# A change to a kernel

A Trainium2 kernel in raw Bass. Each change is traced through the code before it is run; then its result is given, and at the end why.

## The inputs

From the reference program:

~~~python
D_MODEL = 2048
BATCH = 1
SEQ = 256
DEPTH = 1
SSM_WIDTH = D_MODEL // 2
SSM_GROUP = 16
SSM_GROUPS = SSM_WIDTH // SSM_GROUP
SSM_STATE = 64
ATTN_WIDTH = D_MODEL - SSM_WIDTH
HEAD_DIM = 128
N_HEADS = ATTN_WIDTH // HEAD_DIM
DILATED_BRANCHES = ((128, 1), (512, 4), (2048, 16))
FFN_HIDDEN = ((8 * D_MODEL + 3 * 256 - 1) // (3 * 256)) * 256
IN_PROJ_WIDTH = SSM_WIDTH + 3 * ATTN_WIDTH
N_MOD = 6
DT_MIN = 1e-3
DT_MAX = 1e-1
NORM_EPS = 1e-6
MASK_VALUE = -1e30
DEPTH_2 = 2
GRID_W = 64
CTX_LEN = 256
ROPE_THETA = 10000.0
Q_BLOCK = 128
LN_EPS = 1e-6
RMS_EPS = 1e-6
A_HEADS = 8
A_Q_LORA = 768
A_KV_LORA = 512
A_NOPE = 128
A_ROPE = 64
A_V = 128
A_SCALE = (A_NOPE + A_ROPE) ** -0.5
B_HEADS = 8
B_KV_HEADS = 2
B_GROUP = B_HEADS // B_KV_HEADS
B_HEAD_DIM = 128
B_SCALE = B_HEAD_DIM ** -0.5
A_WIDTH = A_HEADS * A_V
B_WIDTH = B_HEADS * B_HEAD_DIM
ATTN_WIDTH_2 = A_WIDTH + B_WIDTH
C_EXPAND = 2
C_WIDTH = C_EXPAND * D_MODEL
C_GROUPS = 16
N_EVEN = (DEPTH_2 + 1) // 2
def setup_inputs(seed=0):
    out = dict(first_inputs(seed))
    for name, value in second_inputs(seed + 1).items():
        if name != "x":
            out[name + "_2"] = value
    return out
def setup_inputs(seed=0):
    import zlib
    import numpy as np
    out = dict(_drawn_inputs(seed))
    spreads = {}
    factors = {'norm1_w': 8.0,
     'ssm_a_re': 64.0,
     'ssm_a_im': 64.0,
     'ssm_log_dt': 64.0,
     'ssm_b_re': 64.0,
     'ssm_b_im': 64.0,
     'ssm_c_re': 64.0,
     'ssm_c_im': 64.0,
     'q_norm_w': 8.0,
     'k_norm_w': 8.0,
     'norm2_w': 8.0,
     'ctx_2': 8.0,
     'c_ctx_2': 5.682,
     'ada_b_2': 8.0,
     'ln_b_2': 4.135,
     'w_in_attn_2': 3.416,
     'wq_b_2': 8.0,
     'q_lora_norm_2': 8.0,
     'kv_lora_norm_2': 8.0,
     'wkv_b_2': 5.081,
     'q_norm_b_2': 24.734,
     'k_norm_b_2': 26.119,
     'w_out_attn_2': 3.517}
    for name, (base, spread) in spreads.items():
        noise = np.random.default_rng([zlib.crc32(name.encode()), seed]).standard_normal(out[name].shape)
        drawn = base * np.exp(spread * noise) if base else spread * noise
        out[name] = __import__('jax').numpy.asarray(drawn.astype(out[name].dtype))
    for name, factor in factors.items():
        out[name] = (out[name] * factor).astype(out[name].dtype)
    return out
~~~

## The kernel

This version passes the check below. Parts that the changes do not touch are left out, as marked.

~~~python
from contextlib import ExitStack
import numpy as np
import concourse.bass as bass
from concourse import mybir
P = 128
D = 2048
S = 256
TT = S // P
KT = D // P
CW = 512
F32 = mybir.dt.float32
F32R = mybir.dt.float32r
# ... lines 13 to 39 left out
COLS = {}
_o = 0
for _n, _w in (("c", 16), ("c2", 16), ("cctx", 16), ("n1", 16), ("n2", 16), ("bada", 96), ("bada2", 96), ("qn", 1),
               ("kn", 1), ("ssmd", 8), ("ql", 6), ("kvl", 4), ("are", 32), ("aim", 32), ("ldt", 32), ("slope", 8)):
    COLS[_n] = slice(_o, _o + _w)
    _o += _w
NCOLS = _o
def at(n, per=0, i=None):
    return n if i is None else i * per + n
class Chain:
    def __init__(self, eng, sem):
        self.eng, self.sem, self.n, self.i, self.lo, self.per, self.n0 = eng, sem, 0, None, 0, 0, 0
# ... lines 52 to 54 left out
    def wait(self):
        if self.i is None:
# ... lines 57 to 60 left out
        self.i, self.lo, self.per, self.n0 = i, lo, per, self.n
# ... lines 62 to 65 left out
def program(nc, dram, out):
    ctx = ExitStack()
    sem_names = {}
    def sem(name):
        if name not in sem_names:
            sem_names[name] = ctx.enter_context(nc.semaphore(name))
        return sem_names[name]
# ... lines 73 to 80 left out
    araw = sb(ctx, "araw", [P, 4, 2, CW])
    condz = sb(ctx, "cond_windows", [P, 2, KT, 35])
    sel = sb(ctx, "select", [P, 2, 8])
    powers = sb(ctx, "powers", [P, 2, CW])
# ... lines 85 to 92 left out
    ones = sb(ctx, "ones", [P, P])
    cols = sb(ctx, "cols", [P, NCOLS])
    cond = sb(ctx, "cond", [P, 48])
    modc = sb(ctx, "modc", [P, 192])
    modx = sb(ctx, "modx", [P, 32])
# ... lines 98 to 104 left out
    psum = ctx.enter_context(nc.psum_tensor("psum", [P, 8, CW], F32))
# ... lines 106 to 123 left out
    s_acc, s_red, s_mod = sem("ada_ops"), sem("ada_reduced"), sem("mod_ready")
    s_slot = [sem(f"ada_slot_landed{j}") for j in range(8)]
    s_zc, s_aused, s_condz, s_sel = sem("cond_windows_zero"), sem("ada_round_used"), sem("cond_windows_ready"), sem("select_ready")
# ... lines 127 to 131 left out
    def load(sp, u, src, w=CW, per=0, i=None):
        kn = src.shape[1]
        if i is not None or u >= RING:
            sp.wait_ge(s_lo, at(u - RING + 1, per, i))
        sp.dma_start(raw[:, u % RING, 0:kn, 0:w], src).then_inc(s_raw[u % RING], 16)
    def high(act, u, w=CW, kn=2, per=0, i=None):
        act.wait_ge(s_raw[u % RING], 16 * (u // RING + 1) + (16 if u >= U_AIN + UPC else 0))
        if i is not None or u >= SPLITS:
            act.wait_ge(s_mm, at(u - SPLITS + 1, per, i))
        nc.scalar.copy(whi[:, u % SPLITS, 0:kn, 0:w], raw[:, u % RING, 0:kn, 0:w]).then_inc(s_hi, 1)
    def low(dve, u, w=CW, kn=2, per=0, i=None):
        dve.wait_ge(s_hi, at(u + 1, per, i))
        if i is not None or u >= SPLITS:
# ... lines 145 to 147 left out
    def multiply(pe, u, tiles, kt, last_kt, w=CW, kn=2, per=0, i=None, first_kt=0):
# ... lines 149 to 158 left out
    def multiply_turned(pe, u, kt, bank):
        pe.wait_ge(s_lo, u + 1)
        for k in range(2):
            for f in range(4):
                o = psum[:, bank + f // 2, f % 2 * S:(f % 2 + 1) * S]
                h, lw = (w[:, u % SPLITS, k, f * P:(f + 1) * P] for w in (whi, wlo))
                nc.tensor.matmul(o, h, hh[:, kt + k], start=(kt + k == 0 and f % 2 == 0), stop=False)
                nc.tensor.matmul(o, lw, hh[:, kt + k], start=False, stop=False)
                ins = nc.tensor.matmul(o, h, hl[:, kt + k], start=False, stop=(kt + k == KT - 1 and f % 2 == 1))
# ... lines 168 to 196 stand in the diff
            n = r // 8
            st = next(k for k, (p0, np_, v) in enumerate(PE_SETS) if p0 <= n < p0 + np_)
            p0, np_, vectors = PE_SETS[st]
            if r == 8 * p0:
                if st == 0:
                    pe.wait_ge(s_condz, 4)
                elif SET_BANKS[st][0] == SET_BANKS[st - 1][1]:
                    pe.wait_ge(s_mcol, st)
                else:
# ... lines 206 to 212 stand in the diff
                    kt, g = (2 * r + e) % 16, 2 * half + e
                    ins = nc.tensor.matmul(psum[32 * g:32 * g + 32, SET_BANKS[st][0]],
                                           condz[:, vectors - 1, kt, 3 - pi:35 - pi],
                                           slot(2 * r + e)[0][:, half * CW:(half + 1) * CW], start=(pi == 0 and kt < 2),
                                           stop=(pi == np_ - 1 and kt >= 14), tile_position=(0, 32 * g))
            ins.then_inc(s_aused, 1)
    def set_rounds(st):
        return 8 * (PE_SETS[st][0] + PE_SETS[st][1])
    def set_row_act(act, st):
        act.wait_ge(s_aused, set_rounds(st))
# ... lines 223 to 225 left out
    def set_turn_pe(pe, st):
# ... lines 227 to 230 left out
        np_, vectors = PE_SETS[st][1:]
# ... lines 232 to 235 left out
                ins = nc.tensor.matmul(o[:, 4 * half + j], arow[:, j * P:(j + 1) * P], sel[:, half, 0:n],
                                       start=True, stop=True)
        ins.then_inc(s_atr, 1)
    def set_store_dve(dve, st):
        p0, np_, vectors = PE_SETS[st]
        c0, n = 8 * PE_PAIRS[p0], 8 * np_
# ... lines 242 to 251 stand in the diff
        elif q < 36:
# ... lines 253 to 298 stand in the diff
        for t in range(TT):
            for c in range(4):
                ch(nc.vector.bn_stats(stat[:, t, c], src[:, t, c * CW:(c + 1) * CW]))
        norm_rest_dve(dve, ch, k, src, xn, rms)
    def norm_rest_dve(dve, ch, k, src, xn, rms, beside=None):
# ... lines 304 to 318 left out
        for cs in (slice(0, CW), slice(CW, D)):
            for t in range(TT):
                if rms:
                    ins = nc.vector.tensor_scalar(xn[:, t, cs], src[:, t, cs], rstd[:, t], None, ALU.mult)
                else:
                    ins = nc.vector.tensor_scalar(xn[:, t, cs], src[:, t, cs], mv[:, t, 0:1], rstd[:, t],
# ... lines 325 to 363 left out
    def gate_dve(dve, k, col0, diag, r0=0, r1=4):
        for r in range(r0, r1):
# ... lines 366 to 368 left out
            for j in range(4):
                c = col0 + 4 * r + j
                ins = nc.vector.tensor_scalar(diag[:, r % 2, j * P:(j + 1) * P], ident[:], modc[:, c:c + 1], None,
                                              ALU.mult)
            ins.then_inc(s_diag, 1)
    def gate_pe(pe, k, diag, bank=6, r0=0, r1=4):
        for r in range(r0, r1):
# ... lines 376 to 379 left out
            nc.tensor.matmul(psum[:, bank], ones[:], diag[:, r % 2], start=True, stop=True).then_inc(s_grow, 1)
# ... lines 381 to 385 left out
    arawf = araw[:].rearrange("p a b c -> p (a b c)")
# ... lines 387 to 394 left out
    powf = powers[:].rearrange("p a b -> p (a b)")
# ... lines 396 to 401 left out
    ct = [v.rearrange("p (r g d c) -> p r g d c", r=2, g=16, d=4) for v in (xf, arawf)]
# ... lines 403 to 409 left out
    count = xf[:, 512:1024].rearrange("p (t s) -> p t s", t=TT)
# ... lines 411 to 427 left out
    s_mh, s_ones = sem("minus_half"), sem("ones")
# ... lines 429 to 434 left out
    def ssm_params_dve(dve, ch):
# ... lines 436 to 439 left out
        are, aim = cols[:, COLS["are"]], cols[:, COLS["aim"]]
# ... lines 441 to 536 left out
    def ssm_params_act(act):
        act.wait_ge(s_const, 16)
        nc.scalar.activation(small[0], cols[:, COLS["ldt"]], ACT.Exp).then_inc(s_fun, 1)
# ... lines 540 to 589 left out
    def skip_act(act):
        for i in range(4):
            for pp in range(4):
                ins = nc.scalar.copy(d4[32 * i:32 * i + 32, pp::4], cols[32 * pp:32 * pp + 32, COLS["ssmd"]])
# ... lines 594 to 608 left out
    def u4_part(copy, b, pp):
        for i in range(4):
            src = psum[32 * pp:32 * pp + 32, 4:6].rearrange("p b (f m i) -> p b f m i", f=2, i=4)[:, :, :, :, i]
            ins = copy(u4(b)[32 * i:32 * i + 32, :, pp::4], src)
# ... lines 613 to 740 left out
    def a1_turn_pe(pe, h, i=None):
# ... lines 742 to 744 left out
        if i is not None or h >= 1:
# ... lines 746 to 750 left out
    def a1_qkT_act(act, h, i=None):
        act.wait_ge(s_qc, 1)
        act.wait_ge(s_qkt, at(h + 1, 1, i))
        if i is not None or h >= 1:
            act.wait_ge(s_sc, at(h, 1, i))
        nc.scalar.activation(qkT[:, 0], psum[:, 2, 0:S], ACT.Copy, scale=qcol[:, 0:1])
        nc.scalar.activation(qkT[:, 1], psum[:, 2, S:2 * S], ACT.Copy, scale=cols[:, COLS["kn"]]).then_inc(s_qkT, 1)
    def a1_scores_pe(pe, h, i=None):
        pe.wait_ge(s_qkT, at(h + 1, 1, i))
        if i is not None or h >= 1:
# ... lines 761 to 765 left out
    def a1_max_dve(dve, ch, h, i=None):
        dve.wait_ge(s_sc, at(h + 1, 1, i))
        if i is not None or h >= 1:
            dve.wait_ge(s_pt, at(h, 1, i))
        sl = cols[:, bass.ds(at(COLS["slope"].start + h, 1, i), 1)]
# ... lines 771 to 776 left out
    def a1_exp_act(act, h, i=None):
        act.wait_ge(s_mx, at(h + 1, 1, i))
        for t in range(TT):
            ins = nc.scalar.activation(prob[:, t], prob[:, t], ACT.Exp, bias=neg[:, t:t + 1])
        ins.then_inc(s_ex, 1)
    def a1_prob_dve(dve, ch, h, i=None):
        dve.wait_ge(s_ex, at(h + 1, 1, i))
        ch(nc.vector.tensor_tensor(prob, prob, count, ALU.mult))
# ... lines 785 to 788 left out
    def a1_pturn_pe(pe, h, i=None):
# ... lines 790 to 792 left out
        if i is not None or h >= 1:
            pe.wait_ge(s_pT, at(h, 1, i))
        for kt in range(2):
# ... lines 796 to 799 left out
    def a1_pT_act(act, h, i=None):
        act.wait_ge(s_pt, at(h + 1, 1, i))
        if i is not None or h >= 1:
            act.wait_ge(s_pv, at(h, 1, i))
        nc.scalar.copy(probT, psum[:, 0].rearrange("p (k s) -> p k s", k=2)).then_inc(s_pT, 1)
    def a1_pv_pe(pe, h, i=None):
        pe.wait_ge(s_pT, at(h + 1, 1, i))
        if i is not None or h >= 1:
# ... lines 808 to 868 left out
    def glu_dve(dve):
        for n in range(5):
            if n < 4:
                dve.wait_ge(s_gt, n + 1)
                v = yT[:, 2 * n:2 * n + 2]
                nc.vector.tensor_tensor(v, v, psum[:, 4 + n % 2].rearrange("p (a b) -> p a b", a=2),
                                        ALU.mult).then_inc(s_gy, 1)
            if n >= 1:
# ... lines 877 to 883 stand in the diff
                load(sp, u0 + j, w_rows(w, 2 * order[j % UPC], 2)[:, :, bass.ds(at(c0 + (j // UPC) * CW, 2 * CW, i), CW)],
                     per=2 * UPC, i=i)
        if peel:
            step(None)
        for i in range(int(peel), steps):
            step(i)
    def pairs_act(act, u0, steps, evac, beside=None):
        def step(i, first=False, beside=None):
            for j in range(2 * UPC):
                if evac and j % UPC == 3 and not (first and j == 3):
# ... lines 894 to 897 left out
        step(None, True)
        if beside:
            step(1)
            step(2, beside=beside)
        for i in range(3 if beside else 1, steps):
            step(i)
        if evac:
            evac(act, 2 * steps - 1, 0, None)
    def pairs_dve(dve, u0, steps, evac=None, ch=None, ch_per=0, before_last=None):
        def step(i, first=False):
            for j in range(2 * UPC):
                if evac and j % UPC == 3 and not (first and j == 3):
                    evac(dve, j // UPC - 1, 2, i)
                if first and u0 == U_OUT and j < 7:
                    continue
                g = 7 if u0 == U_OUT else 6
                if i is None and j in (g, g + 1):
                    gate_dve(dve, 0 if u0 == U_OUT else 2, 32 if u0 == U_OUT else 128, diag, j - g + 2, j - g + 3)
                low(dve, u0 + j, per=2 * UPC, i=i)
        step(None, True)
        for i in range(1, steps):
            step(i)
# ... lines 920 to 923 left out
    def pairs_pe(pe, u0, steps, s_ev, b0=0, beside=None):
        def step(i, first=False, beside=None):
            for j in range(2 * UPC):
                c = j // UPC
                if j % UPC == 0 and not first:
# ... lines 929 to 932 left out
        step(None, True)
        if beside:
            step(1)
            step(2, beside=beside)
        for i in range(3 if beside else 1, steps):
            step(i)
# ... lines 939 to 946 left out
    def in_load(sp, n):
        c = IN_ORDER[n // UPC]
        load(sp, U_IN + n, w_rows(dram["w_in"][0], 2 * (n % UPC), 2)[:, :, c * CW:(c + 1) * CW])
# ... lines 950 to 956 left out
    def glu_load(sp, n):
        c, j = n // 4, n % 4
        load(sp, U_GLU + n, w_rows(dram["ssm_w_glu"][0], 2 * j, 2)[:, :, c * CW:(c + 1) * CW])
    def in_sp(sp):
        for n in range(8 * UPC):
# ... lines 962 to 965 left out
            if n == 48:
                sp.wait_ge(s_y, 1)
                sp.dma_start(dist, dram["dist"].rearrange("(t p) s -> p t s", p=P)).then_inc(s_dist, 16)
                sp.dma_start(count, dram["count"].rearrange("(t p) s -> p t s", p=P)).then_inc(s_dist, 16)
# ... lines 970 to 972 left out
        slots_sp(sp, 64, 72)
        for n in range(3, 8):
            glu_load(sp, n)
        slots_sp(sp, 72, 104)
# ... lines 977 to 1152 left out
    def in_dve(dve, ch):
        for n in range(44):
            if n < 8:
                turn_dve(dve, 0, h32, mscale, modc[:, 0:16], n, n + 1)
# ... lines 1157 to 1227 left out
    def out_sp(sp):
        for n in range(4 * UPC):
            load(sp, U_OUT + n, w_rows(dram["w_out"][0], 2 * (n % UPC), 2)[:, :, (n // UPC) * CW:(n // UPC + 1) * CW])
            if n == 3:
                sp.wait_ge(s_pr, 8)
                sp.dma_start(x[:], dram["x"][0].rearrange("(t p) n -> p t n", p=P)).then_inc(s_x, 16)
            if n < 28:
                slots_sp(sp, 104 + 2 * n, 106 + 2 * n)
    def out_pe(pe):
        for n in range(4 * UPC):
# ... lines 1238 to 1245 left out
            if n in (4, 5, 7, 8):
                r = (4, 5, 7, 8).index(n)
# ... lines 1248 to 1255 left out
    def out_act(act):
        for n in range(7, 4 * UPC):
            if n in (7, 8, 10, 11):
                r = (7, 8, 10, 11).index(n)
# ... lines 1260 to 1264 left out
    def gated(dve, ch, c, per, i, u0, dst, src, scale, s_ev, row, mixed_tmp, b0=0):
# ... lines 1266 to 1273 left out
        nc.vector.scalar_tensor_tensor(out=dst[:, :, cs], in0=src[:, :, cs], scalar=scale, in1=mixed_tmp,
                                       op0=ALU.mult, op1=ALU.add).then_inc(s_ev, 1)
        dve.wait_ge(s_ev, at(c + 1, per, i))
        for t in range(TT):
            ch(nc.vector.bn_stats(stat[:, t, at(c, per, i)], dst[:, t, cs]))
# ... lines 1279 to 1285 left out
    ffn_slots = sb(f2, "ffn_slots", [P, 4, 2 * CW])
# ... lines 1287 to 1291 left out
    lng = sb(f, "lng", [P, D])
# ... lines 1293 to 1295 left out
    ADA24 = (0, 2, 5, 7, 9, 11, 13, 15)
    BANK = (0, 4, 0, 4)
    class Hidden:
        def __init__(self, name, u0, wg, wu, wd, gcol, ucol, steps, fourier):
            self.u0, self.wg, self.wu, self.wd, self.gcol, self.ucol = u0, wg, wu, wd, gcol, ucol
            self.steps, self.fourier = steps, fourier
# ... lines 1302 to 1308 left out
        def used(self, c, j):
            return (self.u0 + j + 1) if isinstance(c, int) and c == 0 else c * 24 + (self.u0 - 8 + j + 1)
    def hidden_sp(sp, H, c, q=None, perq=0, lo=0):
        n = 24 if not isinstance(c, int) or c > 0 else 16
        before = (c - 1) * CW if isinstance(c, int) else sp.snap((c - 1) * CW)
        for j in range(n):
            if j < 16:
                w, col = ((H.wg, H.gcol), (H.wu, H.ucol))[j // 8]
                src = w_rows(w, 2 * (j % 8), 2)[:, :, bass.ds(before + (CW + col), CW)]
            else:
                jj = j - 16
                rows = H.wd.rearrange("(k p) n -> k p n", p=P)[bass.ds(4 * (c - 1) + 2 * (jj % 2), 2)]
                src = rows.rearrange("k p n -> p k n")[:, :, (jj // 2) * CW:(jj // 2 + 1) * CW]
            load(sp, src=src, **H.unit(c, j))
            if not H.fourier and c == 0 and j == 15:
                sp.wait_ge(s_oev, 4)
# ... lines 1325 to 1338 stand in the diff
        sp.dma_start(dft[:, :, 0:129], table[:, :, 0:129]).then_inc(s_dft, 16)
        sp.dma_start(dft[:, :, 129:256], table[:, :, 257:384]).then_inc(s_dft, 16)
        sp.dma_start(dft2[:], dram["dft2"].rearrange("(t p) n -> p t n", p=P)).then_inc(s_dft, 16)
        sp.dma_start(lng[:], dram["ln_g_2"][1].partition_broadcast(P)).then_inc(s_rows, 16)
        sp.dma_start(lnb[:], dram["ln_b_2"][1].partition_broadcast(P)).then_inc(s_rows, 16)
    def hidden_end_sp(sp, H):
        c = H.steps
        for jj in range(8):
            src = w_rows(H.wd, 4 * (c - 1) + 2 * (jj % 2), 2)[:, :, (jj // 2) * CW:(jj // 2 + 1) * CW]
            load(sp, H.u0 + 24 * c - 8 + jj, src)
    def hidden_high_act(act, H, c, r):
        act.wait_ge(H.a, c)
        if r == 0:
            act.wait_ge(s_mm, H.used(c, -1))
        nc.scalar.copy(hidh[:, 2 * r:2 * r + 2], hid4[:, 2 * r:2 * r + 2]).then_inc(H.h, 1)
    def hidden_low_dve(dve, H, c, r):
        dve.wait_ge(H.h, c * 2 + (r - 1))
        if r == 0:
            dve.wait_ge(s_mm, H.used(c, -1))
        nc.vector.tensor_tensor(hidl[:, 2 * r:2 * r + 2], hid4[:, 2 * r:2 * r + 2],
                                hidh[:, 2 * r:2 * r + 2].bitcast(F32), ALU.subtract).then_inc(H.l, 1)
    def hidden_silu_act(act, H, c):
        act.wait_ge(s_mm, H.used(c, 7))
# ... lines 1362 to 1376 left out
    def hidden_act(act, H, c):
        first = isinstance(c, int) and c == 0
        if first:
            turn_act(act, 4 if H.fourier else 1, h32, hh, 0, 4)
            high(act, **H.unit(c, 4))
        for j in range(4 if first else 0, 16 if first else 24):
            if not first:
                for r in range(2):
                    if j == PARTS_AT[H.fourier][r]:
# ... lines 1386 to 1388 left out
            if not H.fourier and c == 9:
                if j == 2:
                    set_row_act(act, 3)
                if j in (14, 16, 20, 22):
                    r = (14, 16, 20, 22).index(j)
                    gate_act(act, 1, row2, 7, r, r + 1)
            if not H.fourier and c == 10 and j in range(6, 21, 2):
                turn_act(act, 2, h32, ch_h, j // 2 - 3, j // 2 - 2)
            if H.fourier and c == 6 and j in (14, 16, 20, 22):
                r = (14, 16, 20, 22).index(j)
                gate_act(act, 3, row2, 7, r, r + 1)
            if H.fourier and j == 23:
                hidden_store_act(act, H, c)
            if not first or j > 4:
                high(act, **H.unit(c, j))
            if first and 5 <= j < 9:
                turn_act(act, 4 if H.fourier else 1, h32, hh, j - 1, j)
        if H.fourier and first:
            hidden_store_act(act, H, c)
    def hidden_end_act(act, H):
# ... lines 1409 to 1411 left out
        for jj in range(8):
            high(act, H.u0 + 24 * c - 8 + jj)
    def hidden_up_dve(dve, H, c):
        dve.wait_ge(s_mm, H.used(c, 15))
        later = not isinstance(c, int) or c >= 1
        if H.fourier:
# ... lines 1418 to 1444 left out
    def hidden_add_dve(dve, H, c, n):
        dve.wait_ge(s_mm, H.used(c, 17 + 2 * n))
        o = xacc[:, :, n * CW:(n + 1) * CW]
        nc.vector.tensor_tensor(o, o, psum[:, BANK[n]:BANK[n] + 2], ALU.add).then_inc(H.dv, 1)
    def first_turn_dve(dve, H, r0, r1):
        if H.fourier:
            turn_dve(dve, 4, h32, mscale, modc[:, 144:160], r0, r1)
        else:
            turn_dve(dve, 1, h32, mscale, modc[:, 48:64], r0, r1)
    def hidden_dve(dve, H, c, q=None, perq=0, lo=0):
        first, second = (isinstance(c, int) and c == v for v in (0, 1))
        n = 16 if first else 24
        if first:
            first_turn_dve(dve, H, 0, 3)
            if H.fourier:
                low(dve, H.u0 + 3)
            first_turn_dve(dve, H, 3, 4)
        for j in range(4 if first else 0, n):
            if not first:
                for r in range(2):
                    if j == PARTS_AT[H.fourier][r]:
                        hidden_low_dve(dve, H, c, r)
                if second and j == 3 and not H.fourier:
                    hidden_up_dve(dve, H, 0)
                if not second and j in (1, 3):
                    hidden_add_dve(dve, H, c - 1, 2 + j // 2)
                if H.fourier and j == 7:
                    hidden_product_dve(dve, H, c - 1)
                if j == 19:
                    hidden_up_dve(dve, H, c)
# ... lines 1475 to 1480 stand in the diff
                        gate_dve(dve, 1, 80, diag, 2 + (j - 15) // 2, 3 + (j - 15) // 2)
                    if j in (18, 19):
                        ctx_stats_dve(dve, chd[0], j - 18)
                    if j == 21:
                        ctx_norm_dve(dve, chd[0])
                if H.fourier and c == 6:
# ... lines 1487 to 1490 left out
                if not H.fourier and c == 10 and j in range(4, 19, 2):
                    turn_dve(dve, 2, h32, mscalex, modx[:, 0:16], j // 2 - 2, j // 2 - 1, (7, 7))
                if second and j == 21:
                    dve.wait_ge(s_zero, 3 if H.fourier else 1)
                if j in (21, 23):
                    hidden_add_dve(dve, H, c, (j - 21) // 2)
# ... lines 1497 to 1506 stand in the diff
            ada_store(dve, q)
    def hidden_end_dve(dve, ch, H):
        c = H.steps
        for n in (2, 3):
            hidden_add_dve(dve, H, c - 1, n)
# ... lines 1512 to 1514 left out
        for jj in range(8):
            low(dve, H.u0 + 24 * c - 8 + jj)
            if jj in (5, 7):
                hidden_tail_dve(dve, ch, H, (jj - 5) // 2)
# ... lines 1519 to 1535 left out
    def last_norm_dve(dve, ch):
# ... lines 1537 to 1541 left out
        for t in range(TT):
            ch(nc.vector.scalar_tensor_tensor(out=x[:, t], in0=x[:, t], scalar=mv[:, t, 0:1], in1=lng[:],
# ... lines 1544 to 1576 left out
    def hidden_down_pe(pe, H, c, jj, unit):
        n = jj // 2
        if jj < 2:
            pe.wait_ge(H.l, c * 2 - 1 + jj)
        if jj == 0:
# ... lines 1582 to 1585 left out
        if jj == 2 and (not isinstance(c, int) or c >= 2):
            pe.wait_ge(H.dv, c * 4 - 4)
        if jj in (4, 6):
            pe.wait_ge(H.dv, c * 4 + (n - 5))
        multiply(pe, tiles=[(hidh, hidl, t, BANK[n] + t) for t in range(TT)], kt=2 * (jj % 2), last_kt=3, **unit)
    def hidden_pe(pe, H, c, q=None, perq=0, lo=0):
        first = isinstance(c, int) and c == 0
        later = not isinstance(c, int) or c >= 2
        k, kn = (4, 5) if H.fourier else (1, 1)
        if first:
            turn_pe(pe, k, xn, kn, 0, 4)
        for j in range(16 if first else 24):
            if first and j < 8:
                pe.wait_ge(s_hl, 8 * k + j + 1)
            if j == 0 and not first:
# ... lines 1601 to 1603 left out
            if j == 8 and not first:
                pe.wait_ge(H.a, c * 1)
            if j < 16:
                multiply_turned(pe, H.unit(c, j)["u"], 2 * (j % 8), 2 * (j // 8))
                if first and j < 4:
                    turn_pe(pe, k, xn, kn, j + 4, j + 5)
            else:
                hidden_down_pe(pe, H, c, j - 16, H.unit(c, j))
            if not first:
                if H.fourier and j == 3:
# ... lines 1614 to 1625 stand in the diff
            if H.fourier and c == 6 and j in (11, 13, 17, 19):
                r = (11, 13, 17, 19).index(j)
# ... lines 1628 to 1634 stand in the diff
    def hidden_end_pe(pe, H):
        c = H.steps
        if H.fourier:
            hidden_dft2_pe(pe, H, c - 1)
        for jj in range(8):
            hidden_down_pe(pe, H, c, jj, {"u": H.u0 + 24 * c - 8 + jj})
    ffn = Hidden("ffn", U_FFN, dram["w_ffn_gate"][0], dram["w_ffn_up"][0], dram["w_ffn_down"][0], 0, 0, FFN_CH, False)
    fou = Hidden("fourier", U_FOU, dram["w_in_fourier_2"][0], dram["w_in_fourier_2"][0], dram["w_out_fourier_2"][0],
                 4096, 0, FCH, True)
    def ffn_steps(eng, step):
        for c, q in enumerate((None, 20, 22, 32, 34, 36, 38, 40, 42, None, None)):
            step(c, q, 0, 0)
    def fourier_steps(eng, step):
# ... lines 1648 to 1653 stand in the diff
    kvb = sb(g2, "kvb", [P, 4, 512])
    qb = sb(g2, "qb", [P, TT, 1024])
    g1 = ExitStack()
    ch_h = sb(g1, "ctxh", [P, KT, S], F32R)
    ch_l = sb(g1, "ctxl", [P, KT, S], F32R)
    g1.close()
# ... lines 1660 to 1678 left out
    kbT = powers
# ... lines 1680 to 1683 left out
    prob2 = arawf[:, 0:1024].rearrange("p (t s) -> p t s", t=TT)
    pT2 = arawf[:, 1024:2048].rearrange("p (k s) -> p k s", k=4)
    junk2 = arawf[:, 0:1024]
    rtmp = arawf[:, 2048:3072]
    diag2 = rtmp.rearrange("p (r n) -> p r n", r=2)
    kpe = arawf[:, 3584:3712].rearrange("p (t n) -> p t n", t=TT)
    rope_a = arawf[:, 3712:3968].rearrange("p (t n) -> p t n", t=TT)
# ... lines 1691 to 1709 left out
    def ctx_norm_dve(dve, ch):
        ch(nc.vector.tensor_scalar(mscalex[:], modx[:, 16:32], 1.0, None, ALU.add))
# ... lines 1712 to 1717 left out
    def ctx_load(sp, k):
        c, w = CTX[k // UPC]
        load(sp, U_CTX + k, w_rows(dram["w_in_attn_2"][0], 2 * (k % UPC), 2)[:, :, c:c + w], w)
# ... lines 1721 to 1773 left out
    def ctx_dve(dve, ch):
# ... lines 1775 to 1779 left out
        for k in range(-8, 3 * UPC):
# ... lines 1781 to 1784 left out
            if k == 4:
                ch(nc.vector.tensor_scalar(mscale[:], modc[:, 112:128], 1.0, None, ALU.add))
                norm_rest_dve(dve, ch, 3, x, xn, False)
            if 11 <= k < 19:
                turn_dve(dve, 3, h32, mscale, modc[:, 96:112], k - 11, k - 10)
            low(dve, U_CTX + k, CTX[k // UPC][1] if k >= 0 else CW)
    AIN = ((0, 512, 0), (512, 320, 2), (768, 512, 4), (2368, 512, 0), (1344, 512, 2), (1856, 512, 4))
    def ain_sp(sp):
        w = dram["w_in_attn_2"][0]
# ... lines 1794 to 1820 left out
    def ain_act(act):
        for a in range(6 * UPC):
            if a == 3:
                ctx_evac(act, 2)
            elif a % UPC == 3:
# ... lines 1826 to 1828 left out
            if a in (28, 29, 30, 36, 37, 38, 39):
                z_turn_act(act, (28, 29, 30, 36, 37, 38, 39).index(a))
# ... lines 1831 to 1894 left out
    def rope(ch, v, heads, n, table, tmp, done=None):
# ... lines 1896 to 1905 left out
        ins = V.tensor_tensor(v, v, t, ALU.add)
        ch(ins)
        ch.wait()
        if done is not None:
            V.tensor_copy(st6[:, 0, 0:1], st6[:, 0, 1:2]).then_inc(done, 1)
    def ain_dve(dve, ch):
        for a in range(6 * UPC):
# ... lines 1913 to 1916 left out
            if a in (29, 31, 32, 37, 38, 39, 40):
                z_turn_dve(dve, (29, 31, 32, 37, 38, 39, 40).index(a))
# ... lines 1919 to 1926 left out
    def ain_pe(pe):
        pe.wait_ge(s_hl, 32)
        for a in range(6 * UPC):
# ... lines 1930 to 1933 left out
            if a in (24, 25, 26, 32, 33, 34, 35):
                z_turn_pe(pe, (24, 25, 26, 32, 33, 34, 35).index(a))
# ... lines 1936 to 1939 left out
    def z_turn_pe(pe, r):
# ... lines 1941 to 1947 left out
        for j in range(4):
            if r < 3:
                src = cq[:, j % 2, (2 * r + j // 2) * P:(2 * r + j // 2 + 1) * P]
            else:
                src = ckv[:, j, (r - 3) * P:(r - 2) * P]
            ins = nc.tensor.transpose(psum[:, 6 + r % 2, j * P:(j + 1) * P], src, ident[:])
        ins.then_inc(s_zt, 1)
    def z_turn_act(act, r):
        act.wait_ge(s_zt, r + 1)
        if r < 3:
            for j in range(2):
                c = COLS["ql"].start + 2 * r + j
                ins = nc.scalar.activation(cqTh[:, 2 * r + j], psum[:, 6 + r % 2, j * S:(j + 1) * S], ACT.Copy,
                                           scale=cols[:, c:c + 1])
        else:
            c = COLS["kvl"].start + r - 3
            ins = nc.scalar.activation(ckvTh[:, r - 3], psum[:, 6 + r % 2], ACT.Copy, scale=cols[:, c:c + 1])
        ins.then_inc(s_zh, 1)
    def z_turn_dve(dve, r):
        dve.wait_ge(s_zh, r + 1)
        for j in range(2 if r < 3 else 1):
            if r < 3:
                c, i0, o, h = (COLS["ql"].start + 2 * r + j, psum[:, 6 + r % 2, j * S:(j + 1) * S],
                               cqTl[:, 2 * r + j], cqTh[:, 2 * r + j])
            else:
                c, i0, o, h = COLS["kvl"].start + r - 3, psum[:, 6 + r % 2], ckvTl[:, r - 3], ckvTh[:, r - 3]
            ins = nc.vector.scalar_tensor_tensor(out=o, in0=i0, scalar=cols[:, c:c + 1], in1=h.bitcast(F32),
# ... lines 1975 to 2000 left out
    def pair_load(sp, i, s):
        kn, w = pair_unit(s)
        if s < 6:
            src = w_rows(dram["wq_b_2"][0], s, 1)[:, :, 384 * i:384 * i + 384]
        elif s in (8, 9):
            src = w_rows(dram["wkv_b_2"][0], 2 * (s - 8), 2)[:, :, 512 * i:512 * i + 512]
        else:
            c = 2880 + CW * GATE_COLS[i]
            src = w_rows(dram["w_in_attn_2"][0], 2 * gate_unit(s), 2)[:, :, c:c + CW]
        load(sp, U_PAIR + 16 * i + s, src, w)
# ... lines 2011 to 2018 left out
    def pair_mult(pe, i, s):
# ... lines 2020 to 2028 left out
        elif s in (8, 9):
# ... lines 2030 to 2088 left out
        for kt in range(4):
# ... lines 2090 to 2097 left out
        for kt in range(4):
# ... lines 2099 to 2102 left out
    def pairs_pe2(pe):
        for s in range(6):
            pair_mult(pe, 0, s)
            if s in (0, 1, 3):
                k_turn_pe(pe, (0, 1, 3).index(s))
# ... lines 2108 to 2143 left out
        ins = nc.scalar.copy(qT2[:, 0], psum[:, 0, 0:S])
# ... lines 2145 to 2329 left out
    def mid_norm_dve(dve, ch):
# ... lines 2331 to 2346 left out
        nc.vector.tensor_copy(neg[:, 0:1], cols[:, 0:1]).then_inc(s_xn, 2)
# ... lines 2348 to 2359 left out
    def rest_sp(sp):
        ctx_sp(sp)
        sp.wait_ge(s_tp, 24)
        sp.dma_start(rope_a[:], dram["rope_a"].rearrange("(t p) n -> p t n", p=P)).then_inc(s_ropes, 16)
        sp.dma_start(rope_b[:], dram["rope_b"].rearrange("(t p) n -> p t n", p=P)).then_inc(s_ropes, 16)
        sp.dma_start(wqk[:, 0], dram["q_norm_b_2"][0].partition_broadcast(P)).then_inc(s_ropes, 16)
        sp.dma_start(wqk[:, 1], dram["k_norm_b_2"][0].partition_broadcast(P)).then_inc(s_ropes, 16)
# ... lines 2367 to 2372 left out
        sp.dma_start(gain3, dram["ln_g_2"][0].partition_broadcast(P)).then_inc(s_rows, 16)
        sp.dma_start(bias3[:], dram["ln_b_2"][0].partition_broadcast(P)).then_inc(s_rows, 16)
# ... lines 2375 to 2430 left out
    def _(sp):
        sp.dma_start(cols[:], dram["cols"]).then_inc(s_const, 16)
        sp.dma_start(ident[:], dram["ident"]).then_inc(s_one, 16)
        sp.dma_start(pre[:, 1024:3072].rearrange("p (r n) -> p r n", r=2), dram["b_pad"].rearrange("r p n -> p r n")).then_inc(s_b, 16)
        slots_sp(sp, 0, 4)
        sp.dma_start(x[:], dram["x"][0].rearrange("(t p) n -> p t n", p=P)).then_inc(s_x, 16)
        sp.dma_start(pre[:, 4096:6144].rearrange("p (r n) -> p r n", r=2), dram["c_pad"].rearrange("r p n -> p r n")).then_inc(s_cpad, 16)
# ... lines 2438 to 2444 left out
    def _(pool):
# ... lines 2446 to 2449 left out
        nc.gpsimd.memset(ones[:], 1.0).then_inc(s_ones, 1)
# ... lines 2451 to 2464 left out
    def _(act):
        act.wait_ge(s_const, 16)
        nc.scalar.activation(cond[:], cols[:, 0:48], ACT.Silu).then_inc(s_sil, 1)
        act.wait_ge(s_zc, 1)
        for v, c in enumerate(("c", "c2")):
            nc.scalar.activation(condz[:, v, :, 3], cols[:, COLS[c]], ACT.Silu).then_inc(s_condz, 1)
        nc.scalar.activation(condz[:, 1, :, 7], cols[:, COLS["cctx"]], ACT.Silu).then_inc(s_condz, 2)
# ... lines 2472 to 2488 left out
    def _(dve):
# ... lines 2490 to 2501 left out
        nc.vector.tensor_scalar(qcol[:], cols[:, COLS["qn"]], HD ** -0.5, None, ALU.mult).then_inc(s_qc, 1)
# ... lines 2503 to 2524 left out
    def _(pe):
# ... lines 2526 to 2573 left out
def kernel(**inputs):
# ... lines 2575 to 2606 left out
    dram = {k: nc.dram_tensor("in_" + k, v.shape, F32, kind="ExternalInput").ap() for k, v in arrays.items()}
# ... lines 2608 to 2611 left out
~~~

## The check

Each version is built for the chip and then run in the instruction-level simulator with its race detector on. The run must end, and the outputs must be finite and agree with the reference within bounds. A version can fail by a data race, a semaphore race, a deadlock, NaN or inf, wrong values, a read of memory that it has not written, or a refusal by the build. The simulator fills memory that was never written with NaN and refuses most reads of bytes that still belong to an earlier tile.

## Change 1, to the kernel above

~~~diff
--- before.py
+++ after.py
@@ -168,29 +168,40 @@
         ins.then_inc(s_mm, 1)
     def lat(b0):
         return [(hh, hl, t, b0 + t) for t in range(TT)]
-    PE_PAIRS = (0, 1, 2, 3, 4, 5, 6, 7, 8, 9, 12, 13, 14, 15)
-    PE_SETS = ((0, 4, 1), (4, 2, 1), (6, 4, 1), (10, 4, 2))
+    PE_PAIRS = (0, 1, 2, 3, 4, 5, 6, 7, 8, 9, 12, 13, 14)
+    PE_SETS = ((0, 4, 1), (4, 2, 1), (6, 4, 1), (10, 3, 2))
     SET_BANKS = ((6, 7), (6, 7), (6, 7), (7, 7))
-    PHASES = ((0, 8), (64, 8), (160, 4))
-    ADA_ROUNDS = 8 * len(PE_PAIRS)
+    R_FFN = 80
+    SLOT_USES = (8, 20)
     def slot(m):
-        ph = (m >= 64) + (m >= 160)
-        k, n = m - PHASES[ph][0], PHASES[ph][1]
-        b = k % n
-        if ph == 0:
-            t = start_slots[:, b]
-        elif ph == 1:
+        if m < 64:
+            return start_slots[:, m % 8], s_slot[m % 8], 16 * (m // 8 + 1)
+        if m < 160:
+            k = m - 64
+            b = k % 8
             t = arawf[:, 1024 * b:1024 * b + 1024] if b < 4 else kt4f[:, 1024 * (b - 4):1024 * (b - 3)]
-        else:
-            t = ffn_slots[:, b]
-        return t, s_slot[b], 16 * ((0, 8, 20)[ph] + k // n + 1), (m - n) // 2 + 1 if k >= n else 0
+            return t, s_slot[b], 16 * (SLOT_USES[0] + k // 8 + 1)
+        return ffn_slot(*divmod(m - 160, 6))
+    def ffn_slot(step, k):
+        s = 8 * step + k
+        return ffn_slots[:, s % 4], s_slot[4 + s % 4], 16 * (SLOT_USES[1] + s // 4 + 1)
     def slots_sp(sp, m0, m1):
         for m in range(m0, m1):
             pair, kt = PE_PAIRS[m // 16], m % 16
             w, c = (dram["w_ada"][0], pair) if pair < 12 else (dram["ada_w_2"][0], pair - 12)
-            t, landed, _, used = slot(m)
-            if used:
-                sp.wait_ge(s_aused, used)
+            t, landed, _ = slot(m)
+            if 8 <= m < 64 or 72 <= m < 160:
+                sp.wait_ge(s_aused, (m - 8) // 2 + 1)
+            elif m >= 160:
+                step, k = divmod(m - 160, 6)
+                if k < 2:
+                    if step:
+                        sp.wait_ge(s_aused, R_FFN + 3 * step)
+                elif k < 4:
+                    if step:
+                        sp.wait_ge(s_dual, 2 * step - 3 + k - 1)
+                else:
+                    sp.wait_ge(s_aused, R_FFN + 3 * step + 1)
             sp.dma_start(t, w[kt * P:(kt + 1) * P, c * 1024:(c + 1) * 1024]).then_inc(landed, 16)
     def rounds_pe(pe, r0, r1):
         for r in range(r0, r1):
@@ -206,7 +217,7 @@
                     pe.wait_ge(s_arow, st)
             pi = n - p0
             for e in range(2):
-                _, landed, count, _ = slot(2 * r + e)
+                _, landed, count = slot(2 * r + e)
                 pe.wait_ge(landed, count)
             for half in range(2):
                 for e in range(2):
@@ -242,10 +253,10 @@
         bias = cols[:, COLS["bada"].start + c0:COLS["bada"].start + c0 + n]
         dve.wait_ge(s_atr, st + 1)
         if vectors == 2:
-            nc.vector.tensor_tensor(modx[:], psum[:, 7, n:2 * n], bias, ALU.add)
+            nc.vector.tensor_tensor(modx[:, 0:n], psum[:, 7, 32:32 + n], bias, ALU.add)
         nc.vector.tensor_tensor(modc[:, c0:c0 + n], psum[:, 7, 0:n], bias, ALU.add).then_inc(s_mcol, 1)
-    def dve_rank(q):
-        return q - 20 if q < 24 else q - 28
+    def pair_rank(q):
+        return (q - 20) // 2 if q < 24 else (q - 28) // 2
     def ada_src(q):
         if q < 24:
             w, c = dram["w_ada"][0], q
@@ -253,46 +264,73 @@
             w, c = dram["ada_w_2"][0], q - 24
         else:
             w, c = dram["ada_w_2"][1], q - 36
-        return w.rearrange("(k p) n -> p k n", p=P), c * CW
-    def ada_load(sp, q, jj):
-        src, c = ada_src(q)
-        g = dve_rank(q)
-        for n in (2 * jj, 2 * jj + 1):
-            if g == 0 and n < 4:
-                sp.wait_ge(s_aused, set_rounds(2))
-            else:
-                sp.wait_ge(s_acc, 16 * g + 2 * (n - 3))
-            sp.dma_start(araw[:, n % 4], src[:, 2 * n:2 * n + 2, c:c + CW]).then_inc(s_slot[4 + n % 4], 16)
-    acc = powers
-    def ada_sum(dve, q, jj):
-        g = dve_rank(q)
-        if jj == 0 and g >= 2:
-            dve.wait_ge(s_red, g - g % 2)
-        for kt in range(4 * jj, 4 * jj + 4):
-            if kt % 2 == 0:
-                dve.wait_ge(s_slot[4 + kt // 2 % 4], 16 * (20 + 2 * g + kt // 8 + 1))
-            c0 = 0 if q < 24 else 16
-            dst, w, s = acc[:, q % 2], araw[:, kt // 2 % 4, kt % 2], cond[:, c0 + kt:c0 + kt + 1]
-            if kt == 0:
-                ins = nc.vector.tensor_scalar(dst, w, s, None, ALU.mult)
-            else:
-                dve.wait_ge(s_acc, 16 * g + kt)
-                ins = nc.vector.scalar_tensor_tensor(out=dst, in0=w, scalar=s, in1=dst, op0=ALU.mult, op1=ALU.add)
-            ins.then_inc(s_acc, 1)
+        return w, c * CW
+    def ada_load(sp, q, kt):
+        w, c = ada_src(q)
+        n = 16 * pair_rank(q) + kt
+        if n < 4:
+            sp.wait_ge(s_aused, set_rounds(2))
+        else:
+            sp.wait_ge(s_acc, n - 3)
+        sp.dma_start(arawf[:, 1024 * (kt % 4):1024 * (kt % 4) + 1024],
+                     w[kt * P:(kt + 1) * P, c:c + 2 * CW]).then_inc(s_slot[kt % 4], 16)
+    acc = powers[:].rearrange("p a b -> p (a b)")
+    def ada_sum(dve, q, kt):
+        g = pair_rank(q)
+        if kt == 0 and g:
+            dve.wait_ge(s_red, g)
+        dve.wait_ge(s_slot[kt % 4], 16 * (SLOT_USES[1] + 4 * g + kt // 4 + 1))
+        c0 = 0 if q < 24 else 16
+        w, s = arawf[:, 1024 * (kt % 4):1024 * (kt % 4) + 1024], cond[:, c0 + kt:c0 + kt + 1]
+        if kt == 0:
+            ins = nc.vector.tensor_scalar(acc, w, s, None, ALU.mult)
+        else:
+            dve.wait_ge(s_acc, 16 * g + kt)
+            ins = nc.vector.scalar_tensor_tensor(out=acc, in0=w, scalar=s, in1=acc, op0=ALU.mult, op1=ALU.add)
+        ins.then_inc(s_acc, 1)
     def ada_reduce(pe, q):
-        g = dve_rank(q)
-        pe.wait_ge(s_acc, 16 * (g + 2))
+        g = pair_rank(q)
+        pe.wait_ge(s_acc, 16 * (g + 1))
         if g:
             pe.wait_ge(s_mod, g)
-        for c in range(2):
-            for j in range(4):
-                ins = nc.tensor.matmul(psum[:, 6, 4 * c + j:4 * c + j + 1], acc[:, c, j * P:(j + 1) * P], ones[:, 0:1],
+        for j in range(8):
+            ins = nc.tensor.matmul(psum[:, 6, j:j + 1], acc[:, j * P:(j + 1) * P], ones[:, 0:1], start=True, stop=True)
+        ins.then_inc(s_red, 1)
+    def ada_store(dve, q):
+        dve.wait_ge(s_red, pair_rank(q) + 1)
+        bias = cols[:, COLS["bada"].start + 4 * q:COLS["bada"].start + 4 * q + 8]
+        nc.vector.tensor_tensor(modc[:, 4 * q:4 * q + 8], psum[:, 6, 0:8], bias, ALU.add).then_inc(s_mod, 1)
+    s_dual, s_dred = sem("two_vector_ops"), sem("two_vector_reduced")
+    def dual_load(sp, kt):
+        t, landed, _ = ffn_slot(kt // 2, 6 + kt % 2)
+        sp.wait_ge(s_aused, R_FFN + 3 * (kt // 2) + 2)
+        sp.dma_start(t, dram["ada_w_2"][0][kt * P:(kt + 1) * P, 3 * 1024:4 * 1024]).then_inc(landed, 16)
+    def dual_sum(dve, kt):
+        w, landed, count = ffn_slot(kt // 2, 6 + kt % 2)
+        dve.wait_ge(landed, count)
+        if kt:
+            dve.wait_ge(s_dual, kt)
+        for v in range(2):
+            s = cond[:, 16 + 16 * v + kt:17 + 16 * v + kt]
+            if kt == 0:
+                ins = nc.vector.tensor_scalar(acc2[:, v], w, s, None, ALU.mult)
+            else:
+                ins = nc.vector.scalar_tensor_tensor(out=acc2[:, v], in0=w, scalar=s, in1=acc2[:, v],
+                                                     op0=ALU.mult, op1=ALU.add)
+        ins.then_inc(s_dual, 1)
+    def dual_reduce(pe):
+        pe.wait_ge(s_dual, 16)
+        pe.wait_ge(s_mod, 8)
+        for v in range(2):
+            for j in range(8):
+                ins = nc.tensor.matmul(psum[:, 6, 8 * v + j:8 * v + j + 1], acc2[:, v, j * P:(j + 1) * P], ones[:, 0:1],
                                        start=True, stop=True)
-        ins.then_inc(s_red, 2)
-    def ada_store(dve, q):
-        dve.wait_ge(s_red, dve_rank(q) + 2)
-        bias = cols[:, COLS["bada"].start + 4 * q:COLS["bada"].start + 4 * q + 8]
-        nc.vector.tensor_tensor(modc[:, 4 * q:4 * q + 8], psum[:, 6, 0:8], bias, ALU.add).then_inc(s_mod, 2)
+        ins.then_inc(s_dred, 1)
+    def dual_store(dve):
+        dve.wait_ge(s_dred, 1)
+        bias = cols[:, COLS["bada"].start + 120:COLS["bada"].start + 128]
+        nc.vector.tensor_tensor(modc[:, 120:128], psum[:, 6, 0:8], bias, ALU.add)
+        nc.vector.tensor_tensor(modx[:, 24:32], psum[:, 6, 8:16], bias, ALU.add)
     s_st, s_rs, s_xn = sem("norm_stats"), sem("norm_rstd"), sem("normed")
     s_tp, s_h32, s_hh, s_hl = sem("turned"), sem("turned32"), sem("turned_high"), sem("turned_low")
     def norm_dve(dve, ch, k, src, xn, rms):
@@ -877,7 +915,6 @@
                 k = slice(2 * n - 2, 2 * n)
                 dve.wait_ge(s_gh, n)
                 nc.vector.tensor_tensor(hl[:, k], yT[:, 2 * n - 2:2 * n], hh[:, k].bitcast(F32), ALU.subtract).then_inc(s_gl, 1)
-    ADA_AFTER = (0, 2, 3, 5, 6, 8, 9, 11)
     def pairs_sp(sp, u0, w, steps, i0=0, c0=0, peel=False, order=tuple(range(8))):
         def step(i):
             for j in range(2 * UPC):
@@ -1325,14 +1362,16 @@
             if H.fourier and c == 0 and j == 15:
                 tables_sp(sp)
             if not H.fourier and c == 9 and j == 0:
-                sp.wait_ge(s_acc, 16 * 16)
+                sp.wait_ge(s_acc, 16 * 8)
                 sp.dma_start(actx, dram["ctx_2"][0].rearrange("(t p) n -> p t n", p=P)).then_inc(s_ctx, 16)
-            pos = ADA24 if n == 24 else ADA_AFTER
-            if q is not None and j in pos:
-                a = pos.index(j)
-                ada_load(sp, q + a // 4, a % 4)
-            if not H.fourier and 1 <= c <= 8 and j % 3 == 2:
-                slots_sp(sp, 160 + 8 * (c - 1) + j // 3, 160 + 8 * (c - 1) + j // 3 + 1)
+            if q is not None and j in ADA24:
+                for kt in range(2 * ADA24.index(j), 2 * ADA24.index(j) + 2):
+                    ada_load(sp, q, kt)
+            if not H.fourier and 1 <= c <= 8:
+                if j % 3 == 2 and j < 18:
+                    slots_sp(sp, 160 + 6 * (c - 1) + j // 3, 160 + 6 * (c - 1) + j // 3 + 1)
+                if j in (20, 23):
+                    dual_load(sp, 2 * (c - 1) + (j - 20) // 3)
     def tables_sp(sp):
         sp.wait_ge(s_post, 2)
         table = dram["dft"].rearrange("(t p) n -> p t n", p=P)
@@ -1475,6 +1514,7 @@
                 if not H.fourier and c == 9:
                     if j == 8:
                         set_store_dve(dve, 3)
+                        dual_store(dve)
                     if j == 10:
                         gate_dve(dve, 1, 80, diag, 0, 2)
                     if j in (15, 17):
@@ -1497,10 +1537,11 @@
             low(dve, **H.unit(c, j))
             if first and j < 8:
                 first_turn_dve(dve, H, j, j + 1)
-            pos = ADA24 if n == 24 else ADA_AFTER
-            if q is not None and j in pos:
-                a = pos.index(j)
-                ada_sum(dve, q + a // 4, a % 4)
+            if q is not None and j in ADA24:
+                for kt in range(2 * ADA24.index(j), 2 * ADA24.index(j) + 2):
+                    ada_sum(dve, q, kt)
+            if not H.fourier and not first and c <= 8 and j in (18, 20):
+                dual_sum(dve, 2 * (c - 1) + (j - 18) // 2)
         if H.fourier and first:
             hidden_up_dve(dve, H, 0)
         if q is not None:
@@ -1614,12 +1655,13 @@
                     hidden_dft2_pe(pe, H, c - 1)
                 if H.fourier and j == 19:
                     hidden_dft1_pe(pe, H, c)
-            if not H.fourier and 1 <= c <= 8 and j % 6 == 5:
-                r = 80 + 4 * (c - 1) + j // 6
+            if not H.fourier and 1 <= c <= 8 and j in (5, 11, 17):
+                r = R_FFN + 3 * (c - 1) + j // 6
                 rounds_pe(pe, r, r + 1)
             if not H.fourier and c == 9:
                 if j == 4:
                     set_turn_pe(pe, 3)
+                    dual_reduce(pe)
                 if j in (11, 13, 17, 19):
                     r = (11, 13, 17, 19).index(j)
                     gate_pe(pe, 1, diag, 7, r, r + 1)
@@ -1628,7 +1670,7 @@
                 gate_pe(pe, 3, diag, 7, r, r + 1)
             if not H.fourier and c == 10 and j in range(2, 17, 2):
                 ctx_turn_pe(pe, j // 2 - 1)
-            if q is not None and j == (13 if first else 19):
+            if q is not None and j == 19:
                 ada_reduce(pe, q)
         if H.fourier and first:
             hidden_dft1_pe(pe, H, c)
@@ -1648,6 +1690,7 @@
         for c, q in enumerate((None, None, 44, None, 46, None, None, None)):
             step(c, q, 0, 0)
     chd = []
+    acc2 = lng[:].rearrange("p (v n) -> p v n", v=2)
     condf = condz[:].rearrange("p v k n -> p (v k n)")
     g2 = ExitStack()
     ckv = sb(g2, "ckv", [P, 4, KVL])
~~~

### Trace

**1. Inventory, in diff order.**
- `PE_PAIRS` loses pair 15; set 3 becomes `(10, 3, 2)`; `slot` is rewritten and `ffn_slot` added. `ffn_slots` moves to `s_slot[4..7]`, and the `slots_sp` waits are rewritten.
- `rounds_pe` unpacks three values.
- `set_store_dve` writes `modx[:, 0:n]` from bank 7, columns 32 on.
- The `ada_*` functions work on 1024-wide pairs: `arawf`, `s_slot[0..3]`, `powers`, bank 6, and one increment each on `s_red` and `s_mod`.
- `dual_*` is new: `acc2`, `s_dual`, `s_dred`, bank 6, `modc[120:128]`, `modx[24:32]`.
- `ADA_AFTER` is removed; the `hidden_sp`, `hidden_dve` and `hidden_pe` schedules change.
- `acc2` is a view of `lng`.

**2. Coverage of columns.** Steps c=1..8 run three rounds each, r = 80..103, so m = 160..207. `m // 16` is 10, 11, 12, giving pairs 12, 13, 14. `set_rounds(3)` = 104, which `set_row_act(act, 3)` can reach. Pair 15 reads `3 * 1024:4 * 1024` of `ada_w_2[0]`, with bias at 8·15 = 120. `cond[16 + 16 * v + kt]` selects c2, then cctx. All 16 kt are summed.

**3. Slot counts.** Phases 0 and 1 use each semaphore 8+12 = 20 times, matching `SLOT_USES[1]`. In the FFN, `s = 8 * step + k`, so step 0 k=0 waits for 16·21 and k=4 for 16·22; step 7 k=7 has s=63 and waits for 16·36. Issue order on SP (j=2,5,8,11,14,17,20,23) is increasing s. Pair sums use semaphores 0–3 four times each per pair, so rank 8 kt 0 waits for 16·53. These counts agree.

**4. Slot reuse by PE.** k=4,5 overwrite k=0,1 after `s_aused` reaches R+3·step+1, which is round 0 done. k=6,7 overwrite k=2,3 at R+3·step+2, round 1 done. Next-step k=0,1 overwrite k=4,5 at R+3·step, the previous third round done. Each value is exact.

**5. Slot reuse after the DVE.** k=2,3 of a step overwrite `dual_sum` kt = 2·step−2+(k−2). That sum raises `s_dual` to kt+1 = 2·step−3+k. The code waits for `2 * step - 3 + k - 1`, one less: step 1 k=2 waits for 0, and k=3 waits for 1. Is this a race?

The slot DMA follows `load` at c=2, j=8 on SP, and `load` waits for `s_lo` at u−RING+1. RING's definition is not printed, but `high` adds one extra 16 on every ring semaphore from `U_AIN + UPC` on. The 320-wide chunk at 512 starts exactly there. One extra per ring slot from eight units fits RING = UPC = 8 (2048/256).

The wait then needs `low` for c=2, j=0. The DVE issues that after `dual_sum` at j=18 and j=20 of c=1, and its queue is strict FIFO by the Trainium skill's tensor-engine page. At j=11 the wait covers `low` of j=3. So the DMA follows the read although its own wait is one short; any RING up to 13 would close both cases. The same order puts the DVE's landing wait before the next increment on that semaphore. Waiting for zero merely passes.

**6. Deadlock.** PE round 1 at j=11 needs SP's j=11. SP's j=20 needs that round plus `low` of j=12. The DVE at j=18 needs SP's j=20, and at j=20 needs SP's j=23, whose `load` needs `low` of j=15. No cycle. `ada_load` at j=5 waits for 16g+1, the sum at DVE j=0; `ada_reduce` at PE j=19 needs the sums ending at DVE j=15. The c=8 `ada_store` gives `s_mod` 8 before `dual_reduce` at c=9.

**7. Pair accumulator.** Ranks are 20→0, 22→1, 32→2, …, 42→7, 44→8, 46→9. `acc` is overwritten at kt 0 only after `s_red` ≥ g. The context load waits for 16·8 = 128, exactly eight pairs. The first four loads wait for 80 rounds, when the phase-1 `arawf` slots are spent. c=0 has no q, so `ADA_AFTER` is not missed in the FFN; the printed Fourier call gives q at c=2 and c=4.

**8. Dual accumulator.** kt 0 writes both halves before any read; later kt wait for `s_dual` ≥ kt, and one increment follows the second op. PE waits for 16. Each matmul has an SBUF fp32 128×128 stationary and a one-column moving operand, as in the pair reduce.

Is `lng` free then? Its visible load is in `tables_sp`, after `s_post` 2, in the Fourier part. Whether `lng` shares bytes with `ffn_slots` depends on `f2`'s lifetime and the left-out allocations; the lines are unseen, so this remains an open risk and not a finding.

**9. Stores.** With `condz` columns 3 and 7, c2 lands on row pi and cctx on row 4+pi. At eight columns per row, cctx starts at 32, so `32:32 + n` with n=24 is right where the old `n:2 * n` was not. The turn's column count lies in left-out lines; rows up to 6 must be covered. The printed code does not decide it.

**10. Consumers.** `dual_store` at c=9, j=8 waits for `s_dred`, and its bank 6 is apart from bank 7. `ctx_norm_dve` reads `modx[:, 16:32]` at j=21. Between them, `low` increments `s_lo`, PE waits for it, and a later `low` waits for `s_mm`, so the write is visible unless SPLITS is very large. Columns 16:24 and 24:32 both have writers, under those names.

**11. Weighing.** The one-short `s_dual` wait is the most suspicious line, but `s_lo` in `load` closes it. The riskiest new access is `acc2` over `lng`; its visible later writer is behind `s_post`. The placement of `lng` and the turn width are unseen. No printed line leads to a failure, so a pass is the forecast, with a race through `lng` next.

Verdict before the run: it passes the check (chance of passing: 68 in 100).

### Result

The version passed the check.

## Why change 1 passed

A near version failed with a data race:

~~~text
RaceCondition: Single-core race (core 0)
WRITE(araw) without proper synchronization with prior op WRITE(araw) that updates ada_slot_landed0 to 336, but this WRITE only waited on ada_slot_landed0 >= 320. Both are SDMA packets (numbered per (queue, engine) ring, over the whole run, in the order their producers registered them): prior is packets on HWDGE queue of SP (qSPDynamicHW) engines 0,1,2,3,4,5,6,7,8,9,10,11,12,13,14,15 (#289 on engine 0); current is packets on HWDGE queue of SP (qSPDynamicHW) engines 0,1,2,3,4,5,6,7,8,9,10,11,12,13,14,15 (#295 on engine 0): same ring (engine 0), but no packet from #289 up to (not including) #295  [cut]
[cut]
~~~

From that version to this one:

~~~diff
--- before.py
+++ after.py
@@ -1370,5 +1370,5 @@
             if not H.fourier and 1 <= c <= 8:
                 if j % 3 == 2 and j < 18:
-                    slots_sp(sp, 144 + 6 * (c - 1) + j // 3, 144 + 6 * (c - 1) + j // 3 + 1)
+                    slots_sp(sp, 160 + 6 * (c - 1) + j // 3, 160 + 6 * (c - 1) + j // 3 + 1)
                 if j in (20, 23):
                     dual_load(sp, 2 * (c - 1) + (j - 20) // 3)
~~~

The easiest place to break is which `m` each FFN step loads. `rounds_pe` with `r = R_FFN + 3 * (c - 1) + j // 6` reads `slot(2 * r + e)`, m = 160 to 207. `160 + 6 * (c - 1) + j // 3` loads exactly those, so `slot` goes to `ffn_slot`, on `s_slot[4 + s % 4]`, while `ada_load` alone refills `arawf` on `s_slot[kt % 4]`.

In the near version the base is 144. At c=1, j=2 that gives m = 144, below 160, so `slot` returns `arawf` slot 0 and `s_slot[0]`. Its wait is only `s_aused` ≥ 69, long met. `ada_load` kt 0 had already been issued into the same bytes at j=0, raising that semaphore from 320 to 336. That pair is likely the message's: after kt 0 come kt 1, the units of j=1 and j=2, kt 2 and kt 3, then the slot load, six later, as #289 to #295 if each DMA takes one number.

The rule, from the message and the Trainium skill's DMA page: two DMA writes of the same bytes are not ordered by sharing a ring, so the second needs a wait that shows the first complete. Here the base 160 removes the shared bytes. A later starvation of PE rounds with base 144 is not run.

The trace in hindsight. The forecast was right. Step 2 decides it: r = 80 to 103 and m = 160 to 207 agree between loader and PE; steps 1 and 3 add the separate semaphores 4–7 and 0–3, and step 7 adds that the phase-1 `arawf` slots are spent before the pair loads begin. Recounted: 16·21, 16·36, 16·53, 80 rounds and 128 all hold, and the `s_dual` wait is one short (2·step−2 against 2·step−1 for k=2). Step 5 closes it through `load`; RING = 8 there is inferred from `high`, since its definition is in left-out lines, though up to 13 suffices. Steps 8, 9 and 10 left the bytes of `lng`, the turn width and SPLITS open on unseen lines; the pass settles these for the simulated run, not for a chip.

To carry over. When a streamed load is renumbered by a base constant, recompute the first and last index at the loader and at the reader, and check which buffer and semaphore the index selects beside any other stream then refilling that buffer.
